# A change to a kernel

A Trainium2 kernel in raw Bass. Each change is traced through the code before it is run; then its result is given, and at the end why.

## The inputs

From the reference program:

~~~python
D_MODEL = 1024
BATCH = 1
SEQ = 256
DEPTH = 2
ATTN_HEADS = 8
ATTN_HEAD_DIM = 64
ATTN_WIDTH = ATTN_HEADS * ATTN_HEAD_DIM
IDX_HEADS = 4
IDX_HEAD_DIM = 64
MAX_TOPK = 256
Q_BLOCK = 128
HGRN_HEADS = 4
HGRN_KEY_DIM = 128
HGRN_VAL_DIM = 128
HGRN_F_WIDTH = HGRN_HEADS * HGRN_KEY_DIM
HGRN_WIDTH = HGRN_HEADS * HGRN_VAL_DIM
HGRN_CHUNK = 64
D_FF = -(-8 * D_MODEL // (3 * 256)) * 256
ROPE_THETA = 10000.0
EPS = 1e-6
IN_WIDTHS = (ATTN_WIDTH, ATTN_WIDTH, ATTN_WIDTH,
             IDX_HEADS * IDX_HEAD_DIM, IDX_HEAD_DIM, IDX_HEADS,
             HGRN_F_WIDTH, HGRN_F_WIDTH, HGRN_WIDTH, HGRN_WIDTH,
             D_MODEL, D_MODEL)
D_IN = sum(IN_WIDTHS)
DEPTH_2 = 1
D_MIX = D_MODEL
ATTN_WIDTH_2 = D_MIX // 2
HEAD_DIM = 64
N_HEADS = ATTN_WIDTH_2 // HEAD_DIM
CONV_WIDTH = D_MIX - ATTN_WIDTH_2
CONV_GROUPS = CONV_WIDTH // HEAD_DIM
CONV_K = 31
D_IN_2 = 3 * ATTN_WIDTH_2 + N_HEADS + 2 * CONV_WIDTH
D_FF_2 = int(math.ceil((8 * D_MODEL / 3) / 256) * 256)
def setup_inputs(seed=0):
    out = dict(first_inputs(seed))
    for name, value in second_inputs(seed + 1).items():
        if name != "x":
            out[name + "_2"] = value
    return out
def setup_inputs(seed=0):
    import zlib
    import numpy as np
    out = dict(_drawn_inputs(seed))
    spreads = {}
    factors = {'norm_mix': 4.07,
     'norm_ffn': 4.4,
     'q_norm': 8.0,
     'k_norm': 8.0,
     'hgrn_norm': 8.0,
     'hgrn_lower_bound': 6.234,
     'conv_b_2': 64.0,
     'conv_ln_g_2': 37.312,
     'conv_ln_b_2': 200.0,
     'mix_pre_g_2': 13.019,
     'mix_post_g_2': 34.224,
     'ffn_pre_g_2': 27.312,
     'ffn_post_g_2': 36.6,
     'ada_b_2': 4.0}
    for name, (base, spread) in spreads.items():
        noise = np.random.default_rng([zlib.crc32(name.encode()), seed]).standard_normal(out[name].shape)
        drawn = base * np.exp(spread * noise) if base else spread * noise
        out[name] = __import__('jax').numpy.asarray(drawn.astype(out[name].dtype))
    for name, factor in factors.items():
        out[name] = (out[name] * factor).astype(out[name].dtype)
    return out
~~~

## The kernel

This version passes the check below. Parts that the changes do not touch are left out, as marked.

~~~python
import math
from contextlib import ExitStack
import numpy as np
import concourse.bass as bass
from concourse import mybir
F32 = mybir.dt.float32
F32R = mybir.dt.float32r
I32 = mybir.dt.int32
U8 = mybir.dt.uint8
ALU = mybir.AluOpType
ACT = mybir.ActivationFunctionType
AX = mybir.AxisListType.X
P = 128
D = 1024
T = 256
NT = T // P
KC = D // P
DH = 64
H = 8
# ... lines 20 to 23 left out
FF = 2816
FS = FF // 256
CONV_K = 31
SCALE = DH ** -0.5
# ... lines 28 to 33 left out
SPL = 3
UC = 256
# ... lines 36 to 41 left out
CCOLS = {"ident": (0, 128), "vis": (128, 256), "inv": (384, 32), "eps": (416, 1)}
# ... lines 43 to 56 left out
def plan_units():
    units = []
    for b in range(2):
        units += [("tw", b, "ix" + str(j), W_IQ, UC + IKW) for j in range(2)]
        for name, w, kind, n in (("aq", W_AQ, "tw", 2), ("ak", W_AK, "tw", 2), ("av", W_AV, "tw", 2),
                                 ("hf", W_HF, "fm", 2), ("hq", W_HQ, "fm", 2), ("hg", W_HG, "fm", 2),
                                 ("ga", W_GA, "fm", 2), ("hi", W_HI, "tw", 2)):
# ... lines 64 to 68 left out
        units += ffn_units(b)
    for name, w, kind in (("gate0", V_GATE, "fm"), ("val0", V_VAL, "fm"), ("f", V_F, "fm"),
                          ("gate1", V_GATE + UC, "fm"), ("val1", V_VAL + UC, "fm"),
# ... lines 72 to 83 stand in the diff
ADA_STEPS = sorted(set(ADA_STEP))
ADA_GROUPS = [[j for j in range(ADA_LAYER) if ADA_STEP[j] == i] for i in ADA_STEPS]
# ... lines 86 to 90 left out
for _m in range(len(UNITS)):
    LANDED.append((LANDED[_m - RAW] if _m >= RAW else 0) + 16 * dmas_of(_m))
# ... lines 93 to 99 stand in the diff
    kind, b, name = u[:3]
    if kind == "up":
# ... lines 102 to 109 stand in the diff
        if u[0] == "gate" and u[1] < 2 and u[2] == 0:
# ... lines 111 to 118 stand in the diff
        if u[0] == "tw" and e:
# ... lines 120 to 129 stand in the diff
                if bank in last:
                    free.append(last[bank])
                bank = (bank + 1) % 4
# ... lines 133 to 136 left out
BANKS, MOD_FREE = plan_banks()
def build(nc, a, out):
    base = (nc.sbuf_base + 31) // 32 * 32
    def at(name, shape, dt, off_kb):
        return nc.alloc_sbuf_tensor_at(name, shape, dt, offset=base + int(off_kb * 1024))[:]
    raw = [at(f"raw{i}", [P, 2048], F32, 8 * i) for i in range(RAW)]
    wh = [at(f"w_hi{i}", [P, 2048], F32R, 48 + 8 * i) for i in range(SPL)]
    wl = [at(f"w_lo{i}", [P, 2048], F32R, 72 + 8 * i) for i in range(SPL)]
    xT = at("xT", [P, KC, T], F32, 96)
    hh = at("h_hi", [P, KC, T], F32R, 104)
    hl = at("h_lo", [P, KC, T], F32R, 112)
    hn = at("h_norm", [P, KC, T], F32, 120)
# ... lines 149 to 151 left out
    rs = at("rstd", [P, T], F32, 198)
# ... lines 153 to 188 left out
    ya_h = at("ya_hi", [P, 4, T], F32R, 175)
    ya_l = at("ya_lo", [P, 4, T], F32R, 179)
# ... lines 191 to 204 left out
    sg = [at(f"silu_g{i}", [P, 512], F32, 183 + 2 * i) for i in range(2)]
    gu = at("gu", [P, 512], F32, 187)
    gu_h = [at(f"gu_hi{i}", [P, 2, T], F32R, 189 + 2 * i) for i in range(2)]
    gu_l = [at(f"gu_lo{i}", [P, 2, T], F32R, 193 + 2 * i) for i in range(2)]
# ... lines 209 to 211 left out
    yc_h = at("conv_out_hi", [P, 4, T], F32R, 148)
    yc_l = at("conv_out_lo", [P, 4, T], F32R, 155)
    sgate = at("conv_gate", [P, 2, T], F32, 192)
    lfa = at("f_abs", [8, T], F32, 152)
# ... lines 216 to 224 stand in the diff
        t = nc.alloc_sbuf_tensor_at(name, shape, dt, offset=top[0])[:]
# ... lines 226 to 231 left out
    ones = small("ones", [P, P])
# ... lines 233 to 242 left out
    mx = small("row_max", [P, NT, H])
    den = small("row_sum", [P, NT, H])
    cact = small("c_act", [P, KC])
    mod = small("mod", [P, 6, KC])
    gain = small("gain2", [P, 4, KC])
    flat_mod = mod.rearrange("p j c -> p (j c)")
    ones_r = at("ones_r", [P, P], F32R, 142)
    rs_t = small("rstd_of_token", [P, NT])
    sbias = at("shift_product", [P, 2, 2], F32, 146)
    assert top[0] <= nc.sbuf_usable_end, top[0] - nc.sbuf_usable_end
    ident = con[:, 0:P]
    vis = con[:, CCOLS["vis"][0]:CCOLS["vis"][0] + 256]
    inv = con[:, CCOLS["inv"][0]:CCOLS["inv"][0] + 32]
    eps = con[:, CCOLS["eps"][0]:CCOLS["eps"][0] + 1]
# ... lines 257 to 259 left out
    S = [nc.alloc_psum_tensor(f"stream{i}", [P, 512], F32)[:] for i in range(4)]
    A = [nc.alloc_psum_tensor(f"steps{i}", [P, 512], F32)[:] for i in range(4)]
    sem = nc.alloc_semaphore
    class Event:
        def __init__(self, name, n=1):
            self.sem, self.n, self.seen = sem(name), n, 0
        def at(self, b, i=0):
            return self.sem, b * self.n + i + 1
        def upto(self, b):
            return self.sem, (b + 1) * self.n
# ... lines 270 to 272 left out
        def step(self):
            self.count += 1
            self.last = (self.sem, self.count)
            return self.sem, 1
        def mark(self, event):
            event.seen += 1
            self.last = (event.sem, event.seen)
            return event.sem, 1
    landed = [sem(f"raw_landed{i}") for i in range(RAW)]
    ada_landed = [sem(f"ada_landed{i}") for i in range(2)]
    split_hi, split_lo, unit_done = sem("split_hi"), sem("split_lo"), sem("unit_done")
    def lo_at(m):
        return split_lo, m + 1
    ada_summed, ada_done = sem("ada_summed"), sem("ada_done")
    evac = {"act": sem("evac_by_act"), "dve": sem("evac_by_dve")}
# ... lines 288 to 291 left out
    n_sq, n_ms, n_rs, n_hn, n_hi, n_lo = (Event(n, k) for n, k in (
        ("norm_squares", 4), ("norm_sum", 1), ("norm_rstd", 1), ("norm_out", 4), ("norm_hi", 4), ("norm_lo", 4)))
    n_fold, p_fold = Event("norm_squares_folded", 4), Event("post_squares_folded", 4)
    p_sq, p_ms, p_rs = Event("post_squares", 4), Event("post_sum"), Event("post_rstd")
    x_hi, x_lo, n_rt, rt_set = Event("x_gained_hi", 4), Event("x_gained_lo", 4), Event("rstd_turned"), Event("rstd_of_token_set")
    sg_silu, d_part = Event("gate_silu_set", 2), Event("down_part", 3)
    x_new = Event("x_updated", 4)
    y_copied = Event("y2_copied", 4)
# ... lines 300 to 305 stand in the diff
    gains_set, ones_rounded = Event("gains_set"), Event("ones_rounded")
    sh_hi, sh_lo, v_sig, g_silu = (Event(n) for n in ("shift_hi", "shift_lo", "value_gate_set", "shifted_silu_set"))
    i_rot, i_t, iT_set = Event("index_rotated", 2), Event("index_transposed", 2), Event("index_T_set", 2)
# ... lines 309 to 312 left out
    a_lg, a_mx, a_ex, a_pt, a_pte, a_pv, a_y, a_yt, a_hi, a_lo = (Event(n, k) for n, k in (
        ("logits", 8), ("row_max_set", 2), ("probs_set", 2), ("probs_transposed", 6), ("probsT_set", 6),
        ("attended", 2), ("y_scaled", 2), ("y_transposed", 2), ("ya_hi_set", 2), ("ya_lo_set", 2)))
    r_k, r_m, r_lv, r_o, r_sq, r_var, r_rs, r_y, r_hi, r_lo, r_free, r_copy = (
        Event(n, k) for n, k in (
            ("keys_set", 1), ("decayed", 8),
            ("pair_products", 10), ("recurrence_out", 2), ("o_squares", 2), ("o_sum", 2), ("o_rstd", 2),
            ("yh_set", 1), ("yh_hi_set", 1), ("yh_lo_set", 1), ("pairs_taken", 5), ("blocks_copied", 3)))
# ... lines 321 to 326 left out
    f_gu, f_hi, f_lo = Event("gu_set", FS), Event("gu_hi_set", FS), Event("gu_lo_set", FS)
    evac["gu"] = f_gu.sem
    c_diag, c_tap, c_pe = Event("diagonals_set", 4), Event("last_chunk_summed"), Event("last_chunk_set")
    c_rows, v_set = Event("cum_rows_set"), Event("values_set")
    c_f, c_cum, c_conv, c_ms, c_mu, c_cen, c_sq, c_var, c_rs, c_aff, c_act, c_hi, c_lo = (
        Event(n, k) for n, k in (
            ("f_parts", 1), ("cum_set", 1), ("conv_set", 1), ("conv_sum", 1), ("conv_mean", 1),
            ("conv_centred", 1), ("conv_squares", 1), ("conv_var", 1), ("conv_rstd", 1), ("conv_affine", 4),
            ("conv_silu", 4), ("conv_hi_set", 4), ("conv_lo_set", 4)))
    def name_of(m):
        return UNITS[m][2]
# ... lines 338 to 352 stand in the diff
    def level_bank(i):
        return A[LEVEL_BANK[i]].rearrange("p (c q) -> p c q", c=RH)
# ... lines 355 to 370 left out
    def load(sp, m):
        slot, done = raw[m % RAW], landed[m % RAW]
        if m >= RAW:
            sp.wait_ge(*lo_at(m - RAW))
        kind, b, name, c, w = UNITS[m]
        if kind == "merge":
# ... lines 377 to 384 stand in the diff
            src = {"tm": "w_in", "tw": "w_in", "fm": "w_in", "out": "w_out", "gate": "w_ffn_in", "up": "w_ffn_in"}[kind]
            if b == 2:
                src = {"w_in": "w_in_2", "w_out": "w_o_2", "w_ffn_in": "w_ffn_in_2"}[src]
            ks = slice(0, KC) if kind != "tw" else slice(0, 4) if first_half(UNITS[m]) else slice(4, 8)
            sp.dma_start(slot[:, 0:held(m)].rearrange("p (k n) -> p k n", n=w),
                         block_cols(a[src], 0 if b == 2 else b, c, w)[:, ks, :]).then_inc(done, 16)
# ... lines 391 to 413 left out
    def _(pe):
        cur = [0]
        def three(dst, w_h, w_l, x_h, x_l, start, stop):
            pe.matmul(dst, w_h, x_h, start=start, stop=False, skip_group_check=True)
            pe.matmul(dst, w_h, x_l, start=False, stop=False, skip_group_check=True)
            return pe.matmul(dst, w_l, x_h, start=False, stop=stop, skip_group_check=True)
# ... lines 420 to 428 left out
        def first_merges(b):
# ... lines 430 to 432 left out
            for i in range(2):
                pe.wait_ge(*lo_at(m + i))
                for e, c in BANKS[m + i][1]:
                    pe.wait_ge(evac[e], c)
                merge_half(m + i, 0).then_inc(m_half.sem, 1)
# ... lines 438 to 450 stand in the diff
                lo = lo.rearrange("p (k n) -> p k n", k=n_k)
                pe.wait_ge(*lo_at(m))
                for e, c in BANKS[m][1]:
                    pe.wait_ge(evac[e], c)
# ... lines 455 to 473 left out
                elif kind == "tw":
                    k0 = 0 if first_half(UNITS[m]) else 4
                    for t, k in in_order(NT, 4):
# ... lines 477 to 480 left out
                        pe.matmul(dst, h_l[:, k0 + k, ts], hi[:, k, :], start=False, stop=False)
                        mm = pe.matmul(dst, h_h[:, k0 + k, ts], lo[:, k, :], start=False, stop=k0 + k == KC - 1)
                elif kind == "merge":
# ... lines 484 to 498 stand in the diff
                    pe.wait_ge(*f_lo.at(b, name))
                    for n in range(KC):
                        for k in range(2):
                            ws = (slice(None), k, slice(P * n, P * n + P))
# ... lines 503 to 505 left out
                        if name == FS - 1 and n in (1, 3, 5):
                            mm.then_inc(d_part.sem, 1)
                else:
                    for n, k in in_order(w // P, KC):
# ... lines 510 to 517 stand in the diff
                                   k == 0 and (n == 0 or own or not by_pair), k == KC - 1)
                        if between and n and k % 2:
                            between(k // 2)
                mm.then_inc(unit_done, 1)
# ... lines 522 to 546 left out
        def norm_sum(ni):
# ... lines 548 to 550 left out
            mm.then_inc(n_ms.sem, 1)
        def square_sum(ni, j):
            pe.wait_ge(*n_sq.at(ni, j))
            for k in (2 * j, 2 * j + 1):
# ... lines 555 to 565 stand in the diff
            return {2 * j: [x_lo.at(ni, j)] for j in pairs}
        def transposes(dst_banks, src, ev, chunks):
# ... lines 568 to 573 left out
        def attend(b, qt, free):
            n_s = P * (qt + 1)
            qs = slice(P * qt, P * qt + P)
            B = A
# ... lines 578 to 616 left out
        def last_chunk():
# ... lines 618 to 620 left out
            for j in range(CONV_K):
# ... lines 622 to 624 left out
                    pe.wait_ge(*c_diag.at(0, j // 8))
# ... lines 626 to 682 stand in the diff
            stream(1)
            pe.wait_ge(*n_rs.at(2 * b + 1))
            stream(3)
            stream(2, normed(2 * b + 1))
            for i in range(2, FS):
                if i - 2 in ADA_STEPS:
                    modulation(b, ADA_STEPS.index(i - 2))
                stream(3 if i < FS - 1 else 2)
# ... lines 691 to 830 left out
        first = attend(2, 0, [evacuated(unit(2, "k1"))])
# ... lines 832 to 843 left out
        next(second)
# ... lines 845 to 866 stand in the diff
        lane = Lane("act_lane")
        cur = [0]
# ... lines 869 to 872 left out
        def f(out_, in_, func, **kw):
            return act.activation(out_, in_, func, **kw)
# ... lines 875 to 882 left out
        def step():
            cur[0] += 1
        def split_ahead():
            split(cur[0] - 1 + SPL)
        def tick(n=1):
            for _ in range(n):
                step()
                split_ahead()
        def here():
            return cur[0] - 1
# ... lines 893 to 897 left out
        def b2(m):
            return bank(m).rearrange("p (c t) -> p c t", c=2)
        def rstd(dst, src, n, ev_in, ev_out, load=True):
            if load:
                act.preload_act_table_set("natural_log_exp_and_others")
            act.wait_ge(*ev_in)
            f(dst, src, ACT.Ln, scale=1.0 / n, bias=eps[0:dst.shape[0], :]).then_inc(*lane.step())
            act.wait_ge(*lane.last)
            f(dst, dst, ACT.Exp, scale=-0.5).then_inc(*lane.mark(ev_out))
        def shift_hi(i):
            f(xs_h[:, :, T:T + 2], mod[:, 3 * i, :].unsqueeze(2).broadcast_to([P, KC, 2]), ACT.Copy).then_inc(*lane.mark(sh_hi))
        def shifted_in(dst, m, func, event):
            act.wait_ge(*evacuated(m))
            for c in range(2):
                ins = f(dst[:, c, :], dst[:, c, :], func, bias=sbias[:, 0, c:c + 1])
                ins.then_inc(*(lane.mark(event) if c else lane.step()))
        def gained_hi(ni, g, j):
            dst = xg_h if ni < 4 else xs_h[:, :, 0:T]
            for k in (2 * j, 2 * j + 1):
                ins = f(dst[:, k, :], xT[:, k, :], ACT.Copy, scale=g(k))
                ins.then_inc(*(lane.mark(x_hi) if k % 2 else lane.step()))
        def square(ni, j):
            f(hn[:, 2 * j:2 * j + 2, :], xT[:, 2 * j:2 * j + 2, :], ACT.Square).then_inc(*lane.mark(n_sq))
        def normed_hi(ni):
            for j in range(4):
                act.wait_ge(*n_hn.at(ni, j))
                if ni < 4:
                    f(hh[:, 2 * j:2 * j + 2, :], hn[:, 2 * j:2 * j + 2, :], ACT.Copy).then_inc(*lane.mark(n_hi))
                else:
# ... lines 927 to 963 stand in the diff
            act.wait_ge(*a_mx.at(b, qt))
            for h in range(H):
                scale = qsc[:, H * qt + h:H * qt + h + 1] if b < 2 else SCALE
                ins = f(pr[:, h, 0:n_s], pr[:, h, 0:n_s], ACT.Exp, scale=scale, bias=mx[:, qt, h:h + 1],
                        accum_out=den[:, qt, h:h + 1])
# ... lines 969 to 983 left out
            src = (B[3] if qt == 0 else B[1]).rearrange("p (c q) -> p c q", c=4)
            f(ya_h[:, :, P * qt:P * qt + P], src, ACT.Copy).then_inc(*lane.mark(a_hi))
            yield
# ... lines 987 to 1000 stand in the diff
                    f(sg[i % 2], sg[i % 2], ACT.Silu).then_inc(*lane.mark(sg_silu))
                    if i == 0:
                        normed_hi(2 * b + 1)
                else:
                    unit_in()
                    if i >= 2:
                        act.wait_ge(*f_gu.at(b, i - 2))
                    f(sg[i % 2], bank(here()), ACT.Silu).then_inc(*emptied())
                tick()
                act.wait_ge(*f_gu.at(b, i))
                if i >= 2:
# ... lines 1012 to 1020 stand in the diff
# ... lines 1021 to 1023 left out
                        f(ada_h[:, j % 4, :], ada_sum[:, j % 4, :], ACT.Copy).then_inc(ada_hi, 1)
# ... lines 1025 to 1027 left out
        def wide_evac(dst, c=0):
# ... lines 1029 to 1252 left out
        f(lfa, z, ACT.Abs, bias=bf).then_inc(*lane.step())
        act.wait_ge(*lane.last)
        f(lfa, lfa, ACT.Exp, scale=-1.0).then_inc(*lane.step())
        act.wait_ge(*lane.last)
        f(lfa, lfa, ACT.Ln, bias=1.0).then_inc(*lane.mark(c_f))
# ... lines 1258 to 1267 left out
        for i, dst in enumerate((qa, ka)):
# ... lines 1269 to 1277 left out
        first, second = attend(2, 0), attend(2, 1)
# ... lines 1279 to 1287 left out
        next(first)
        next(second)
# ... lines 1290 to 1321 stand in the diff
        cur = [0]
        tt, ts_, stt = dve.tensor_tensor, dve.tensor_scalar, dve.scalar_tensor_tensor
# ... lines 1324 to 1333 left out
        def step():
            cur[0] += 1
        def split_ahead(behind=(0,)):
            for n in behind:
                split(cur[0] - 1 + SPL - n)
        def tick(n=1):
            for _ in range(n):
                step()
                split_ahead()
        def here():
            return cur[0] - 1
# ... lines 1345 to 1349 left out
        def fold(j, squares, done):
            dve.wait_ge(*squares)
            tt(hn[:, 2 * j, :], hn[:, 2 * j, :], hn[:, 2 * j + 1, :], ALU.add).then_inc(*lane.mark(done))
        def shift_lo(i):
            dve.wait_ge(*sh_hi.at(i))
            tt(xs_l[:, :, T:T + 2], mod[:, 3 * i, :].unsqueeze(2).broadcast_to([P, KC, 2]),
               xs_h[:, :, T:T + 2].bitcast(F32), ALU.subtract).then_inc(*lane.mark(sh_lo))
        def shifted_evac(dst, i, done):
            unit_in()
            for c in range(2):
                tt(dst[:, c, :], bank(here(), c)[:, 0:T], rs, ALU.mult).then_inc(*lane.step())
            for c in range(2):
                ins = dve.tensor_copy(sbias[:, i, c:c + 1], bank(here(), c)[:, T:T + 1])
                ins.then_inc(*(emptied() if c and done else lane.step()))
        def gained_lo(ni, g, j):
            hi, lo = (xg_h, xg_l) if ni < 4 else (xs_h[:, :, 0:T], xs_l[:, :, 0:T])
            dve.wait_ge(*x_hi.at(ni, j))
            for k in (2 * j, 2 * j + 1):
                ins = stt(lo[:, k, :], xT[:, k, :], g(k), hi[:, k, :].bitcast(F32), ALU.mult, ALU.subtract)
                ins.then_inc(*(lane.mark(x_lo) if k % 2 else lane.step()))
# ... lines 1370 to 1376 left out
        def normalise(ni, g, shift=None):
            def low(j):
                dve.wait_ge(*n_hi.at(ni, j))
                if shift:
                    for k in (2 * j, 2 * j + 1):
                        ins = stt(hl[:, k, :], hn[:, k, :], shift(k), hh[:, k, :].bitcast(F32), ALU.add, ALU.subtract)
                        ins.then_inc(*(lane.mark(n_lo) if k % 2 else lane.step()))
                    return
                tt(hl[:, 2 * j:2 * j + 2, :], hn[:, 2 * j:2 * j + 2, :], hh[:, 2 * j:2 * j + 2, :].bitcast(F32),
                   ALU.subtract).then_inc(*lane.mark(n_lo))
            dve.wait_ge(*n_rs.at(ni))
            for k in range(KC):
                ins = stt(hn[:, k, :], xT[:, k, :], g(k), rs, ALU.mult, ALU.mult)
                ins.then_inc(*(lane.mark(n_hn) if k % 2 else lane.step()))
                if k % 2 and k > 1:
                    low(k // 2 - 1)
            low(3)
# ... lines 1394 to 1476 left out
        def attend(b, qt, bias):
            n_s = P * (qt + 1)
            B = A
# ... lines 1480 to 1543 left out
        def feed_forward(b):
            if b < 2:
                dve.wait_ge(*cact_set.at(0))
# ... lines 1547 to 1557 stand in the diff
                        dve.wait_ge(*n_rs.at(2 * b + 1))
                    scaled_evac(sg[i % 2].rearrange("p (c t) -> p c t", c=2))
# ... lines 1560 to 1562 left out
                if late:
                    dve.wait_ge(*sg_silu.at(b, i))
# ... lines 1565 to 1586 stand in the diff
                tt(gu_l[i % 2].rearrange("p c t -> p (c t)"), gu,
                          gu_h[i % 2].rearrange("p c t -> p (c t)").bitcast(F32), ALU.subtract).then_inc(*lane.mark(f_lo))
# ... lines 1589 to 1600 left out
        def mixer(b):
# ... lines 1602 to 1737 left out
            for j in range(4):
# ... lines 1739 to 1743 left out
                tt(x, A[j], x, ALU.add).then_inc(*lane.mark(x_new))
                if j:
                    gained_lo(2 * b + 2, next_gain, j - 1)
# ... lines 1747 to 1764 stand in the diff
            tt(m, b0, b1, ALU.max).then_inc(*lane.step())
            dve.wait_ge(*lane.last)
            tt(lbt[:, 0, :], b0, m, ALU.subtract).then_inc(*lane.step())
            tt(lbt[:, 1, :], b1, m, ALU.subtract).then_inc(*lane.mark(lb_max))
# ... lines 1769 to 1878 left out
        first, second = (attend(2, qt, vis[:, T - P * (qt + 1):T]) for qt in range(NT))
# ... lines 1880 to 1900 left out
        dve.wait_ge(*c_rs.at(0))
        for c in range(4):
            stt(cv[:, c, :], cv[:, c, :], pc("ln_g", c), rs, ALU.mult, ALU.mult).then_inc(*lane.mark(c_aff))
# ... lines 1904 to 1933 stand in the diff
        return np.ascontiguousarray(x).reshape(-1, P).T
# ... lines 1935 to 1937 left out
    parts = [cols(i[n]) for n in ("norm_mix", "norm_ffn", "hgrn_norm", "hgrn_lower_bound", "mix_pre_g_2",
# ... lines 1939 to 1980 left out
~~~

## The check

Each version is built for the chip and then run in the instruction-level simulator with its race detector on. The run must end, and the outputs must be finite and agree with the reference within bounds. A version can fail by a data race, a semaphore race, a deadlock, NaN or inf, wrong values, a read of memory that it has not written, or a refusal by the build. The simulator fills memory that was never written with NaN and refuses most reads of bytes that still belong to an earlier tile.

## Change 1, to the kernel above

~~~diff
--- before.py
+++ after.py
@@ -72,12 +72,12 @@
                           ("q0", V_Q, "fm"), ("q1", V_Q + UC, "fm"), ("k0", V_K, "fm"), ("k1", V_K + UC, "fm"),
                           ("v0", V_V, "tm"), ("v1", V_V + UC, "tm")):
         units.append((kind, 2, name, w, UC if name != "f" else P))
-    units += [("out", 2, j, UC * j, UC) for j in range(4)]
+    units += [("tout", 2, j, 0, 0) for j in range(4)]
     units += ffn_units(2)
     return units
 UNITS = plan_units()
 U0 = {b: min(n for n, u in enumerate(UNITS) if u[1] == b) for b in range(3)}
-UOUT = {b: min(n for n, u in enumerate(UNITS) if u[:2] == ("out", b)) for b in range(3)}
+UOUT = {b: min(n for n, u in enumerate(UNITS) if u[0] in ("out", "tout") and u[1] == b) for b in range(3)}
 UFF = {b: min(n for n, u in enumerate(UNITS) if u[:2] == ("gate", b)) for b in range(3)}
 ADA_LAYER = 12
 ADA_STEP = (1, 2, 3, 3, 4, 5, 5, 6, 6, 7, 8, 8)
@@ -93,7 +93,7 @@
 def scaled_after(u):
     return u[1] < 2 and (u[2] in ("ix0", "ix1", "aq0", "aq1", "ak0", "ak1") or u[0] in ("gate", "up") and u[2] < 2)
 def shifted(u):
-    return u[1] == 2 and (u[2] in ("gate0", "val0") or u[0] in ("gate", "up") and u[2] == 0)
+    return u[1] == 2 and u[2] in ("gate0", "val0")
 def first_half(u):
     return u[0] == "tw" and u[2][-1] == "0"
 def evac_engine(u):
@@ -102,8 +102,7 @@
         return "gu"
     if kind == "merge" or (kind == "out" and b < 2) or (kind == "gate" and scaled_after(u)) or name in ("val0", "val1", "f") or shifted(u):
         return "dve"
-    return None if kind == "down" or first_half(u) else "act"
-TURN_FREE = []
+    return None if kind in ("down", "tout") or first_half(u) else "act"
 def plan_banks():
     count, bank, last, out, free_at = {"act": 0, "dve": 0, "gu": 0}, 0, {}, [], []
     for u in UNITS:
@@ -111,8 +110,6 @@
             free_at.append(last[3])
             last[3] = ("mod", len(ADA_GROUPS) * (u[1] + 1))
         e = evac_engine(u)
-        if u[:3] == ("gate", 2, 2):
-            TURN_FREE.append(last[3])
         banks, free = [], []
         if e:
             count[e] += 1
@@ -120,10 +117,8 @@
             banks = out[-1][0]
             for x in banks:
                 last[x] = (e, count[e])
-        elif e or first_half(u):
+        elif e or first_half(u) or u[0] == "tout":
             for _ in range(2 if u[0] in ("merge", "tw") or shifted(u) else 1):
-                if bank == 3 and u[0] in ("gate", "up") and u[1] == 2 and u[2] >= 2:
-                    bank = 0
                 if bank == 3 and u[0] in ("gate", "up") and u[1] < 2:
                     bank = 0
                 banks.append(bank)
@@ -216,9 +211,10 @@
     lfm = at("f_min", [8, T], F32, 153)
     y2 = at("y2", [P, KC, T], F32, 128)
     ytmp = at("y2_term", [P, 2, T], F32, 136)
-    yg = at("y_gained", [P, 4, 512], F32, 128)
-    x_tm = at("x_tm", [P, 4, 512], F32, 144)
-    gain_row = at("gain_row", [P, 2, 512], F32, 152)
+    x_tm = at("x_tm", [P, 4, 512], F32, 128)
+    yg = at("y_gained", [P, 4, 512], F32, 136)
+    gain_row = [at("mixer_gain_row", [P, 2, 512], F32, 144), at("ffn_gain_row", [P, 2, 512], F32, 152)]
+    xn = at("x_tm_normed", [P, 4, 512], F32, 167)
     gain_diag = at("gain_diagonal", [P, KC, P], F32, 160)
     top = [base + 199 * 1024]
     def small(name, shape, dt=F32):
@@ -300,6 +296,8 @@
     x2_new = Event("x2_updated", 4)
     g_diag, g_row, g_set = Event("gain_diagonals_set"), Event("gain_rows", 2), Event("gain_rows_set", 2)
     x_turned, x_set, o_sq2, o_rs2 = Event("x_turned", 4), Event("x_tm_set", 4), Event("out_squares", 4), Event("out_rstd", 2)
+    x_scaled = Event("x_tm_scaled_by_act")
+    p_part, x_rs, x_norm, h_turned = Event("out_part", 3), Event("x_tm_rstd", 2), Event("x_tm_normed_set", 2), Event("h_turned", 4)
     ada_hi, ada_lo = sem("ada_hi"), sem("ada_lo")
     ada_read = Event("modulation_read", len(ADA_GROUPS))
     evac["mod"] = ada_read.sem
@@ -338,15 +336,18 @@
     def unit(b, name):
         return next(m for m, u in enumerate(UNITS) if u[1] == b and u[2] == name and u[0] in ("tm", "tw", "fm"))
     def ncols(m):
-        return {"down": UC, "merge": UC}.get(UNITS[m][0], UNITS[m][4])
+        return {"down": UC, "merge": UC, "tout": UC}.get(UNITS[m][0], UNITS[m][4])
     def held(m):
-        return 2048 if UNITS[m][0] in ("down", "merge") else (4 if UNITS[m][0] == "tw" else KC) * ncols(m)
+        return 2048 if UNITS[m][0] in ("down", "merge", "tout") else (4 if UNITS[m][0] == "tw" else KC) * ncols(m)
     def bank(m, i=0):
         return S[BANKS[m][0][i]]
     def evacuated(m):
         return evac[evac_engine(UNITS[m])], BANKS[m][2]
     HEAD_ORDER = (0, 2, 1, 3, 4, 6, 5, 7)
     conv_bank = bank(UOUT[2] + 3)
+    turn_bank = [bank(UOUT[2] + j) for j in range(3)]
+    row_bank = [turn_bank[1:3], [turn_bank[2], conv_bank]]
+    sum_x, rest_x, rs_x = den[:, 0, 4:8], den[:, 1, 2:4], mx[:, 0, 0:2]
     def logit_bank(B, h):
         c = (h // 2) % 2
         return B[h % 2 + 2 * (h // 4)][:, T * c:T * c + T]
@@ -377,8 +378,8 @@
             half = slot.rearrange("p (k n) -> p k n", n=UC)
             sp.dma_start(half[:, 0:4, :], block_cols(a["w_proj_attn"], b, c, w)).then_inc(done, 16)
             sp.dma_start(half[:, 4:8, :], block_cols(a["w_proj_hgrn"], b, c, w)).then_inc(done, 16)
-        elif kind == "down":
-            src = a["w_ffn_out"][b] if b < 2 else a["w_ffn_out_2"][0]
+        elif kind in ("down", "tout"):
+            src = a["w_ffn_out"][b] if b < 2 else a["w_ffn_out_2"][0] if kind == "down" else a["w_o_2"][0]
             sp.dma_start(slot.rearrange("p (k n) -> p k n", n=D),
                          src.rearrange("(k p) n -> p k n", p=P)[:, 2 * name:2 * name + 2, :]).then_inc(done, 16)
         else:
@@ -438,13 +439,22 @@
             pe.wait_ge(*r_lo.at(b))
             for i in range(2):
                 merge_half(m + i, 1).then_inc(unit_done, 1)
+        def turned(hi, lo, x_h, x_l, k0, first, part):
+            for j in range(4):
+                ts, ws = slice(P * (j // 2), P * (j // 2) + P), slice(512 * (j % 2), 512 * (j % 2) + 512)
+                for k in range(2):
+                    mm = three(A[j], x_h[:, k0 + k, ts], x_l[:, k0 + k, ts], hi[:, k, ws], lo[:, k, ws], first and k == 0,
+                               part is not None and k == 1)
+                if part and j < 3:
+                    mm.then_inc(part.sem, 1)
+            return mm
         def stream(count, before=None, between=None):
             for _ in range(count):
                 m = cur[0]
                 cur[0] += 1
                 kind, b, name, _, _ = UNITS[m]
                 w = ncols(m)
-                n_k = {"down": 2, "tw": 4}.get(kind, KC)
+                n_k = {"down": 2, "tout": 2, "tw": 4}.get(kind, KC)
                 hi = wh[m % SPL][:, 0:held(m)]
                 lo = wl[m % SPL][:, 0:held(m)]
                 hi = hi.rearrange("p (k n) -> p k n", k=n_k)
@@ -484,15 +494,12 @@
                     for half in range(2):
                         mm = merge_half(m, half)
                 elif kind == "down" and b == 2:
-                    g_h, g_l = gu_h[name % 2], gu_l[name % 2]
                     pe.wait_ge(*f_lo.at(b, name))
-                    for j in range(4):
-                        ts, ws = slice(P * (j // 2), P * (j // 2) + P), slice(512 * (j % 2), 512 * (j % 2) + 512)
-                        for k in range(2):
-                            mm = three(A[j], g_h[:, k, ts], g_l[:, k, ts], hi[:, k, ws], lo[:, k, ws], name == 0 and k == 0,
-                                       name == FS - 1 and k == 1)
-                        if name == FS - 1 and j < 3:
-                            mm.then_inc(d_part.sem, 1)
+                    mm = turned(hi, lo, gu_h[name % 2], gu_l[name % 2], 0, name == 0, d_part if name == FS - 1 else None)
+                elif kind == "tout":
+                    y_h, y_l, k0 = (ya_h, ya_l, 2 * name) if name < 2 else (yc_h, yc_l, 2 * name - 4)
+                    pe.wait_ge(*(a_lo.upto(2) if name < 2 else c_lo.at(0, k0 + 1)))
+                    mm = turned(hi, lo, y_h, y_l, k0, name == 0, p_part if name == 3 else None)
                 elif kind == "down":
                     ready(0)
                     g_h, g_l = gu_h[name % 2], gu_l[name % 2]
@@ -510,8 +517,6 @@
                         ready(k)
                         ws = (slice(None), k, slice(P * n, P * n + P))
                         x_h, x_l, kk = h_h, h_l, k
-                        if kind == "out" and b == 2:
-                            x_h, x_l, kk = (ya_h, ya_l, k) if k < 4 else (yc_h, yc_l, k - 4)
                         own = shifted(UNITS[m])
                         dst = bank(m, n)[:, 0:T + 2] if own else bank(m)[:, T * n:T * n + T]
                         mm = three(dst, hi[ws], lo[ws], x_h[:, kk, :], x_l[:, kk, :],
@@ -555,11 +560,6 @@
                 mm = pe.matmul(A[0][:, 0:T], ones, hn[:, k, :], start=k == 0, stop=k == KC - 1)
             if j == 3:
                 mm.then_inc(n_ms.sem, 1)
-        def post_sum(i):
-            for j in range(4):
-                pe.wait_ge(*p_fold.at(i, j))
-                mm = pe.matmul(A[0][:, 0:T], ones, hn[:, 2 * j, :], start=j == 0, stop=j == 3)
-            mm.then_inc(p_ms.sem, 1)
         def normed(ni, pairs=range(4)):
             return {2 * j: [n_lo.at(ni, j)] for j in pairs}
         def gained(ni, pairs=range(4)):
@@ -626,57 +626,41 @@
                 mm = pe.matmul(conv_bank[:, 0:T], diag[j], upad[:, 3, j:j + T], start=j == 0, stop=j == CONV_K - 1)
             mm.then_inc(c_tap.sem, 1)
             yield
-        def out_block(m, k, n, x_h, x_l, kk):
-            ws = (slice(None), k, slice(P * n, P * n + P))
-            hi = wh[m % SPL].rearrange("p (k n) -> p k n", k=KC)
-            lo = wl[m % SPL].rearrange("p (k n) -> p k n", k=KC)
-            return three(bank(m)[:, T * n:T * n + T], hi[ws], lo[ws], x_h[:, kk, :], x_l[:, kk, :], k == 0 and n == 0,
-                         k == KC - 1)
-        def first_outs():
-            m = cur[0]
-            cur[0] += SPL
-            pe.wait_ge(*a_lo.upto(2))
-            for i in range(SPL):
-                pe.wait_ge(*lo_at(m + i))
-                for e, c in BANKS[m + i][1]:
-                    pe.wait_ge(evac[e], c)
-                for n in range(2):
-                    for k in range(4):
-                        out_block(m + i, k, n, ya_h, ya_l, k)
-            for i in range(SPL):
-                for k in range(4):
-                    if i == 0:
-                        pe.wait_ge(*c_lo.at(0, k))
-                    for n in range(2):
-                        mm = out_block(m + i, 4 + k, n, yc_h, yc_l, k)
-                mm.then_inc(unit_done, 1)
-        def gain_rows():
-            pe.wait_ge(*g_diag.at(0))
+        def gain_rows(i):
+            pe.wait_ge(*g_diag.at(i))
+            if i == 0:
+                pe.wait_ge(*x_set.at(0, 2))
             for c in range(KC):
-                mm = pe.matmul(A[2 + c // 4][:, P * (c % 4):P * (c % 4) + P], ones, gain_diag[:, c, :], start=True, stop=True)
+                mm = pe.matmul(row_bank[i][c // 4][:, P * (c % 4):P * (c % 4) + P], ones, gain_diag[:, c, :], start=True, stop=True)
                 if c % 4 == 3:
                     mm.then_inc(g_row.sem, 1)
         def turn_x(j):
-            if j == 0:
-                pe.wait_ge(evac[TURN_FREE[0][0]], TURN_FREE[0][1])
+            if j < 3:
+                for e, c in BANKS[UOUT[2] + j][1]:
+                    pe.wait_ge(evac[e], c)
             else:
-                pe.wait_ge(*x_set.at(0, j - 1))
-            pe.wait_ge(*x2_new.at(0, 3))
+                pe.wait_ge(*x_set.at(0, 0))
             for c in range(4):
-                mm = pe.transpose(S[3][:, P * c:P * c + P], xT[:, 4 * (j % 2) + c, P * (j // 2):P * (j // 2) + P], ident)
+                mm = pe.transpose(turn_bank[j % 3][:, P * c:P * c + P], xT[:, 4 * (j % 2) + c, P * (j // 2):P * (j // 2) + P],
+                                  ident)
             mm.then_inc(x_turned.sem, 1)
+        def turn_h(t):
+            pe.wait_ge(*x_norm.at(0, t))
+            if t:
+                pe.wait_ge(*x_scaled.at(0))
+            for k in range(KC):
+                mm = pe.transpose(A[k // 2][:, T * (k % 2) + P * t:T * (k % 2) + P * t + P],
+                                  xn[:, 2 * t + k // 4, P * (k % 4):P * (k % 4) + P], ident)
+                if t and k % 2:
+                    mm.then_inc(h_turned.sem, 1)
         def feed_forward(b):
             if b == 2:
-                pe.wait_ge(*sh_lo.at(1))
-                stream(1, gained(5), between=lambda j: square_sum(5, j))
+                turn_h(0)
+                turn_h(1)
+                stream(1, normed(5))
                 stream(1)
-                stream(2, normed(5))
-                pe.wait_ge(*g_set.upto(0))
-                stream(2)
-                for i in range(1, FS - 1):
-                    if 2 <= i < 6:
-                        turn_x(i - 2)
-                    stream(3)
+                pe.wait_ge(*g_set.upto(1))
+                stream(3 * FS - 2)
                 return
             stream(1, gained(2 * b + 1))
             norm_sum(2 * b + 1)
@@ -845,22 +829,23 @@
         next(taps)
         next(taps)
         next(second)
+        for j in range(3):
+            turn_x(j)
         pe.wait_ge(*c_pe.at(0))
         pe.wait_ge(*c_conv.at(0))
         for k in range(4):
             mm = pe.matmul(conv_bank[:, T:2 * T], ones, cv[:, k, :], start=k == 0, stop=k == 3)
         mm.then_inc(c_ms.sem, 1)
         next(second)
+        turn_x(3)
         pe.wait_ge(*c_sq.at(0))
         for k in range(4):
             mm = pe.matmul(conv_bank[:, 0:T], ones, scr[:, k, :], start=k == 0, stop=k == 3)
         mm.then_inc(c_var.sem, 1)
         next(second)
-        first_outs()
-        pe.wait_ge(*c_rs.at(0))
-        stream(1)
-        post_sum(0)
-        gain_rows()
+        gain_rows(0)
+        stream(4)
+        gain_rows(1)
         feed_forward(2)
     @block.scalar
     def _(act):
@@ -927,37 +912,61 @@
                     for k in (2 * j, 2 * j + 1):
                         ins = f(hh[:, k, :], hn[:, k, :], ACT.Identity, bias=mod[:, 3 * (ni - 4), k:k + 1])
                         ins.then_inc(*(lane.mark(n_hi) if k % 2 else lane.step()))
-        def gain_evac(i):
-            act.wait_ge(*g_row.at(0, i))
-            f(gain_row[:, i, :], A[2 + i], ACT.Copy).then_inc(*lane.mark(g_set))
-        def out_rstd():
-            ss, rest = den[:, 0, 0:4], den[:, 1, 0:2]
+        def diagonal_gains(i):
+            for c in range(KC):
+                ins = f(gain_diag[:, c, :], ident, ACT.Copy, scale=gain[:, 2 + i, c:c + 1])
+                ins.then_inc(*(lane.mark(g_diag) if c == KC - 1 else lane.step()))
+        def rows_in(i):
+            for n in range(2):
+                act.wait_ge(*g_row.at(i, n))
+                f(gain_row[i][:, n, :], row_bank[i][n], ACT.Copy).then_inc(*lane.mark(g_set))
+        def x_turned_in(j):
+            act.wait_ge(*x_turned.at(0, j))
+            f(x_tm[:, j, :], turn_bank[j % 3], ACT.Copy).then_inc(*lane.mark(x_set))
+        def row_factor(dst, sums, rest, t, event):
+            act.wait_ge(*lane.last)
+            f(rest[:, t:t + 1], sums[:, 2 * t:2 * t + 1], ACT.Identity, scale=1.0 / D, bias=eps).then_inc(*lane.step())
+            act.wait_ge(*lane.last)
+            f(dst[:, t:t + 1], sums[:, 2 * t + 1:2 * t + 2], ACT.Ln, scale=1.0 / D, bias=rest[:, t:t + 1]).then_inc(*lane.step())
+            act.wait_ge(*lane.last)
+            f(dst[:, t:t + 1], dst[:, t:t + 1], ACT.Exp, scale=-0.5).then_inc(*lane.mark(event))
+        def out_squares(j, ready):
+            act.wait_ge(*ready)
+            f(hn[:, 2 * j:2 * j + 2, :].rearrange("p c t -> p (c t)"), A[j], ACT.Square, accum_out=den[:, 0, j:j + 1])\
+                .then_inc(*lane.mark(o_sq2))
+        def out_factor(t):
+            row_factor(rs_t, den[:, 0, 0:4], den[:, 1, 0:2], t, o_rs2)
+        def x_squares(j):
+            act.wait_ge(*x2_new.at(0, j))
+            f(hn[:, 2 * j:2 * j + 2, :].rearrange("p c t -> p (c t)"), x_tm[:, j, :], ACT.Square, accum_out=sum_x[:, j:j + 1])\
+                .then_inc(*lane.step())
+        def mixer_out():
+            end = (unit_done, UOUT[2] + 4)
+            act.preload_act_table_set("natural_log_exp_and_others")
+            out_squares(0, p_part.at(0, 0))
+            out_squares(1, p_part.at(0, 1))
+            out_factor(0)
+            out_squares(2, p_part.at(0, 2))
+            x_squares(0)
+            out_squares(3, end)
+            out_factor(1)
+            x_squares(1)
+            row_factor(rs_x, sum_x, rest_x, 0, x_rs)
+            x_squares(2)
+            x_squares(3)
+            row_factor(rs_x, sum_x, rest_x, 1, x_rs)
+            act.wait_ge(*lane.last)
+            f(xn[:, 2, :], x_tm[:, 2, :], ACT.Copy, scale=rs_x[:, 1:2]).then_inc(*lane.mark(x_scaled))
+            for j in range(4):
+                act.wait_ge(*n_hn.at(5, j))
+                f(hh[:, 2 * j:2 * j + 2, :], hn[:, 2 * j:2 * j + 2, :], ACT.Copy).then_inc(*lane.mark(n_hi))
+            rows_in(1)
+        def final_out():
             act.preload_act_table_set("natural_log_exp_and_others")
             for j in range(4):
-                t = j // 2
-                act.wait_ge(*(d_part.at(2, j) if j < 3 else (unit_done, len(UNITS))))
-                f(hn[:, 2 * j:2 * j + 2, :].rearrange("p c t -> p (c t)"), A[j], ACT.Square, accum_out=ss[:, j:j + 1])\
-                    .then_inc(*lane.mark(o_sq2))
-                act.wait_ge(*lane.last)
-                if j % 2 == 0:
-                    f(rest[:, t:t + 1], ss[:, j:j + 1], ACT.Identity, scale=1.0 / D, bias=eps).then_inc(*lane.step())
-                else:
-                    f(rs_t[:, t:t + 1], ss[:, j:j + 1], ACT.Ln, scale=1.0 / D, bias=rest[:, t:t + 1]).then_inc(*lane.step())
-                    act.wait_ge(*lane.last)
-                    f(rs_t[:, t:t + 1], rs_t[:, t:t + 1], ACT.Exp, scale=-0.5).then_inc(*lane.mark(o_rs2))
-        def post(i, src):
-            for j in range(4):
-                ins, ready, ev = src(j)
-                if j == 3:
-                    act.preload_act_table_set("natural_log_exp_and_others")
-                act.wait_ge(*ready)
-                f(hn[:, 2 * j:2 * j + 2, :], ins, ACT.Square).then_inc(*lane.mark(p_sq))
-                f(y2[:, 2 * j:2 * j + 2, :], ins, ACT.Copy).then_inc(*(ev or lane.mark(y_copied)))
-                if ev:
-                    lane.last = (ev[0], BANKS[UOUT[2] + j][2])
-                    if j < 3:
-                        tick()
-            rstd(rs, A[0][:, 0:T], D, p_ms.at(i), p_rs, load=False)
+                out_squares(j, d_part.at(2, j) if j < 3 else (unit_done, len(UNITS)))
+                if j % 2:
+                    out_factor(j // 2)
         def attend(b, qt):
             n_s = P * (qt + 1)
             B = A
@@ -987,14 +996,9 @@
         def feed_forward(b):
             if b < 2:
                 f(ones_r, ones, ACT.Copy).then_inc(*lane.mark(ones_rounded))
-            if b == 2:
-                rstd(rs, A[0][:, 0:T], D, n_ms.at(5), n_rs, load=False)
-                normed_hi(5)
             for i in range(FS):
                 tick()
-                if shifted(UNITS[here()]):
-                    shifted_in(sg[i].rearrange("p (c t) -> p c t", c=2), here(), ACT.Silu, g_silu)
-                elif scaled_after(UNITS[here()]):
+                if scaled_after(UNITS[here()]):
                     if i == 0:
                         rstd(rs, A[0][:, 0:T], D, n_ms.at(2 * b + 1), n_rs)
                     act.wait_ge(*evacuated(here()))
@@ -1012,9 +1016,6 @@
                     act.wait_ge(unit_done, UFF[b] + 3 * (i - 2) + 5)
                 f(gu_h[i % 2].rearrange("p c t -> p (c t)"), gu, ACT.Copy).then_inc(f_hi.sem, 1)
                 lane.last = f_hi.at(b, i)
-                if b == 2 and 3 <= i < 7:
-                    act.wait_ge(*x_turned.at(0, i - 3))
-                    f(x_tm[:, i - 3, :], S[3], ACT.Copy).then_inc(*lane.mark(x_set))
                 if b < 2 and i - 1 in ADA_STEPS:
                     for j in ADA_GROUPS[ADA_STEPS.index(i - 1)]:
                         n = ADA_LAYER * b + j + 1
@@ -1290,32 +1291,29 @@
         act.wait_ge(*c_tap.at(0))
         f(cv[:, 3, :], conv_bank[:, 0:T], ACT.Identity, bias=pc("conv_b", 3)).then_inc(*lane.mark(c_pe))
         next(second)
+        for j in range(3):
+            x_turned_in(j)
+        act.wait_ge(*gains_set.at(1))
         act.wait_ge(*c_ms.at(0))
         f(rs, conv_bank[:, T:2 * T], ACT.Copy, scale=1.0 / 512).then_inc(*lane.mark(c_mu))
         act.wait_ge(*c_cen.at(0))
         f(scr, cv, ACT.Square).then_inc(*lane.mark(c_sq))
+        x_turned_in(3)
+        diagonal_gains(0)
         rstd(rs, conv_bank[:, 0:T], 512, c_var.at(0), c_rs)
         next(second)
+        rows_in(0)
         for c in range(4):
             act.wait_ge(*c_aff.at(0, c))
             f(cv[:, c, :], cv[:, c, :], ACT.Silu, bias=pc("ln_b", c)).then_inc(*lane.mark(c_act))
             act.wait_ge(*lane.last)
             f(yc_h[:, c, :], cv[:, c, :], ACT.Copy).then_inc(*lane.mark(c_hi))
-        act.wait_ge(*gains_set.at(1))
-        for c in range(KC):
-            ins = f(gain_diag[:, c, :], ident, ACT.Copy, scale=gain[:, 3, c:c + 1])
-            ins.then_inc(*(lane.mark(g_diag) if c == KC - 1 else lane.step()))
-        post(0, lambda j: (b2(UOUT[2] + j), (unit_done, UOUT[2] + j + 1), (evac["act"], 1)))
-        shift_hi(1)
-        for j in range(4):
-            act.wait_ge(*x2_new.at(0, j))
-            gained_hi(5, lambda k: gain[:, 1, k:k + 1], j)
-            square(5, j)
-            if j in (1, 2):
-                gain_evac(j - 1)
+        diagonal_gains(1)
+        tick(3)
+        mixer_out()
         tick()
         feed_forward(2)
-        out_rstd()
+        final_out()
     @block.vector
     def _(dve):
         lane = Lane("dve_lane")
@@ -1547,11 +1545,6 @@
             for i in range(FS):
                 step()
                 late = scaled_after(UNITS[here()])
-                shift = shifted(UNITS[here()])
-                if shift:
-                    dve.wait_ge(*n_rs.at(5))
-                    shifted_evac(sg[i].rearrange("p (c t) -> p c t", c=2), 0, True)
-                    normalise(5, lambda k: gain[:, 1, k:k + 1], lambda k: mod[:, 3, k:k + 1])
                 split_ahead()
                 if late:
                     if i == 0:
@@ -1565,22 +1558,13 @@
                     s3 = sg[i % 2].rearrange("p (c t) -> p c t", c=2)
                     tt(s3, s3, rs.unsqueeze(1).broadcast_to([P, 2, T]), ALU.mult).then_inc(*lane.step())
                     dve.wait_ge(*lane.last)
-                elif not shift:
+                else:
                     dve.wait_ge(evac["act"], BANKS[here() - 1][2])
                 unit_in()
                 if i:
                     dve.wait_ge(*f_hi.at(b, i - 1))
                     dve.wait_ge(*f_lo.at(b, i - 1))
-                if shift:
-                    g3 = gu.rearrange("p (c t) -> p c t", c=2)
-                    shifted_evac(g3, 1, False)
-                    dve.wait_ge(*lane.last)
-                    dve.wait_ge(*g_silu.at(0))
-                    for c in range(2):
-                        ins = stt(g3[:, c, :], g3[:, c, :], sbias[:, 1, c:c + 1], sg[i][:, T * c:T * c + T], ALU.add, ALU.mult)
-                        ins.then_inc(*(lane.mark(f_gu) if c else lane.step()))
-                else:
-                    tt(gu, bank(here()), sg[i % 2], ALU.mult).then_inc(*lane.mark(f_gu))
+                tt(gu, bank(here()), sg[i % 2], ALU.mult).then_inc(*lane.mark(f_gu))
                 dve.wait_ge(*f_hi.at(b, i))
                 if i >= 2:
                     dve.wait_ge(unit_done, UFF[b] + 3 * (i - 2) + 5)
@@ -1747,18 +1731,6 @@
             gained_lo(2 * b + 2, next_gain, 3)
             squares_folded(2 * b + 2)
             split_ahead()
-        def post(i, g):
-            dve.wait_ge(*p_rs.at(i))
-            for c in range(KC):
-                if c % 2 == 0 and c:
-                    dve.wait_ge(*lane.last)
-                stt(ytmp[:, c % 2, :], y2[:, c, :], g(c), rs, ALU.mult, ALU.mult).then_inc(*lane.step())
-                if c % 2:
-                    dve.wait_ge(*lane.last)
-                    x = xT[:, c - 1:c + 1, :]
-                    tt(x, x, ytmp, ALU.add).then_inc(*lane.mark(x2_new))
-                    if i == 0 and c > 1:
-                        gained_lo(5, lambda k: gain[:, 1, k:k + 1], c // 2 - 1)
         def setup_lb():
             b0, b1 = pc("lb", 0, 4), pc("lb", 4, 4)
             m = lbt[:, 3, :]
@@ -1904,30 +1876,50 @@
         for c in range(4):
             dve.wait_ge(*c_hi.at(0, c))
             tt(yc_l[:, c, :], cv[:, c, :], yc_h[:, c, :].bitcast(F32), ALU.subtract).then_inc(*lane.mark(c_lo))
-        for j in range(4):
-            if j < 3:
-                tick()
-            fold(j, p_sq.at(0, j), p_fold)
-        shift_lo(1)
-        post(0, lambda c: gain[:, 2, c:c + 1])
-        gained_lo(5, lambda k: gain[:, 1, k:k + 1], 3)
-        tick()
-        feed_forward(2)
-        dve.wait_ge(*x_set.upto(0))
-        def gained_out(j):
-            dve.wait_ge(*o_sq2.at(0, j))
-            tt(yg[:, j, :], A[j], gain_row[:, j % 2, :], ALU.mult).then_inc(*lane.step())
+        def gained_out(i, j):
+            dve.wait_ge(*g_set.at(i, j % 2))
+            dve.wait_ge(*o_sq2.at(i, j))
+            tt(yg[:, j, :], A[j], gain_row[i][:, j % 2, :], ALU.mult).then_inc(*lane.step())
             return lane.last
-        def finished(j, gained):
-            dve.wait_ge(*o_rs2.at(0, j // 2))
+        def finished(i, j, gained):
+            dve.wait_ge(*o_rs2.at(i, j // 2))
             dve.wait_ge(*gained)
             stt(x_tm[:, j, :], yg[:, j, :], rs_t[:, j // 2:j // 2 + 1], x_tm[:, j, :], ALU.mult, ALU.add)\
                 .then_inc(*lane.mark(x2_new))
-        parts = [gained_out(j) for j in range(3)]
-        finished(0, parts[0])
-        parts.append(gained_out(3))
+        tick(2)
+        step()
+        dve.wait_ge(*x_set.upto(0))
+        parts = [gained_out(0, 0), gained_out(0, 1)]
+        for j in range(2):
+            finished(0, j, parts[j])
+        parts += [gained_out(0, 2), gained_out(0, 3)]
+        for j in range(2, 4):
+            finished(0, j, parts[j])
+        dve.wait_ge(*x_rs.at(0, 0))
+        for j in range(2):
+            ins = ts_(xn[:, j, :], x_tm[:, j, :], rs_x[:, 0:1], None, ALU.mult)
+            ins.then_inc(*(lane.mark(x_norm) if j else lane.step()))
+        dve.wait_ge(*x_rs.at(0, 1))
+        dve.wait_ge(*lane.last)
+        ts_(xn[:, 3, :], x_tm[:, 3, :], rs_x[:, 1:2], None, ALU.mult).then_inc(*lane.mark(x_norm))
+        for j in range(5):
+            if j < 4:
+                dve.wait_ge(*h_turned.at(0, j))
+                for k in (2 * j, 2 * j + 1):
+                    ins = ts_(hn[:, k, :], A[j][:, T * (k % 2):T * (k % 2) + T], gain[:, 1, k:k + 1], mod[:, 3, k:k + 1],
+                              ALU.mult, ALU.add)
+                    ins.then_inc(*(lane.mark(n_hn) if k % 2 else lane.step()))
+            if j:
+                dve.wait_ge(*n_hi.at(5, j - 1))
+                tt(hl[:, 2 * j - 2:2 * j, :], hn[:, 2 * j - 2:2 * j, :], hh[:, 2 * j - 2:2 * j, :].bitcast(F32), ALU.subtract)                    .then_inc(*lane.mark(n_lo))
+        split_ahead()
+        tick()
+        feed_forward(2)
+        parts = [gained_out(1, j) for j in range(3)]
+        finished(1, 0, parts[0])
+        parts.append(gained_out(1, 3))
         for j in range(1, 4):
-            finished(j, parts[j])
+            finished(1, j, parts[j])
     ctx.close()
 def _params(i):
     def cols(x):
~~~

### Trace

1. Hunks in order.
- Plan: four layer-2 "out" units become "tout" (row blocks of `w_o_2`, output in `A[0..3]`). `UOUT`, `shifted` and `evac_engine` follow, and the bank-3 skip goes.
- Buffers: `x_tm` moves to 128 KiB, `yg` to 136, `gain_row` to 144 and 152; `xn` is new at 167.
- Five new events; `turn_bank`, `row_bank`, `sum_x`, `rest_x` and `rs_x` are views.
- Loads, PE `turned`, `gain_rows(i)`, `turn_x`, `turn_h`; `first_outs` and `post_sum` go.
- ACT: `mixer_out`, `row_factor`, `final_out`, earlier `diagonal_gains(0)`.
- DVE: `gained_out(i, j)`, `finished`, the normalisation from `A`, and a plain gate 0.

2. Weights. `held` gives 2048 = 2 x 1024, matching `[:, 2*name:2*name+2, :]` with n = D. For name 2, `k0 = 2*name-4 = 0`, the first conv chunk, held in rows 512 and up, which are k = 4, 5. Name 3 waits `c_lo.at(0, 3)`, value 4. `first and k == 0` starts each of the four banks once; `stop` falls on name 3, k = 1. The layout is token tile j//2, columns 512*(j%2).

3. Are the S banks free? The four touts take one bank each, b0 to b0+3, with `e` None, so `last` keeps the earlier evacuations, and `turn_x(0..2)` waits on exactly those. `turn_x(3)` reuses b0 after `x_set.at(0, 0)`. `gain_rows(0)` writes b0+1 and b0+2 after `x_set` = 3. `gain_rows(1)` writes b0+2 and `conv_bank` after `g_diag` = 2, which ACT marks after `rows_in(0)` and after its variance read.
The gates follow: gate0 gets b0, up0 b0+1, gate1 b0+2, up1 b0+3. Could gate1 overwrite a gain row before ACT copies it? `pe.wait_ge(*g_set.upto(1))`, value 4, stands before it. The count 1 + 1 + 31 equals 33 units. Gate0 waits `normed(5)`, which needs ACT copies issued after all the reads of b0 and b0+1.

4. Is `gain_diag` rewritten too early? `diagonal_gains(1)` follows `rows_in(0)`, whose second wait is `g_row` = 2, incremented by the c = 7 matmul. PE matmuls complete in order per the Trainium skill's TensorE page, so all eight reads are over.

5. Bank ownership in A. Tout 0 waits `a_lo.upto(2)`, after attention's last readers. Then ACT squares `A[j]` after `p_part` or `unit_done`, and DVE reads the same bank only after `o_sq2.at(0, j)`. The Trainium skill's PSUM page makes two engines on one bank a collision, reads included; this wait closes it. `turn_h(0)` writes all four banks after `x_norm` = 1, and DVE marks that after both `finished` pairs, which waited on all four `yg` products. `turn_h(1)` touches the same banks, and DVE does not read until `h_turned`, set per bank only on t = 1. While DVE reads `A[0]`, PE may be writing `A[1]`, another bank.

6. Transpose indices. For t = 1, k = 5: source `xn[:, 3, 128:256]`, features 640 to 767; destination `A[2][:, 384:512]`. DVE reads k = 5 from `A[2][:, 256:512]`. They agree. The result is x*rs*gain[1] + mod[3], the same formula as the removed path.

7. The ACT/DVE handshake by hand. ACT: squares 0 and 1, factor 0, square 2, then `x_squares(0)` needs `x2_new` = 1. DVE has products 0 and 1 from `o_sq2` = 2 and `o_rs2` = 1, so it marks 1 and 2. ACT then does square 3, giving `o_sq2` = 4, and factor 1; DVE completes products 2 and 3 and marks 3 and 4. ACT `x_squares(1)` and `x_rs` = 1 need only `x2_new` = 2. No circle is formed.

8. Same-engine hazards. `row_factor` waits `lane.last` before every dependent read. For factor 1 that is `o_sq2` = 4, covering both sums. The ACT rewrite of `hn` in `x_squares(3)` follows that wait too. DVE's write of `hn` waits `h_turned`, hence `x_norm` = 2, hence `x_rs` = 2, marked after all the squares. `x_scaled` covers `xn[:, 2]`; `rs_x` is waited before its use as a scale. `den` columns 0-3 and 4-7 are disjoint, as are the rest columns.

9. Split pacing. ACT ticks 3 + 1, as before. DVE does `tick(2)`, `step()`, `split_ahead()`, `tick()`: splits UOUT+3, +4, +5, +6. Is tout 3 starved? Its low part comes from DVE's first tick, before DVE waits on `o_sq2`. up0 is UOUT+5, split after the hidden-state work, which depends on neither up0 nor gate0. Hence no deadlock.

10. Counts. `n_hn`, `n_hi` and `n_lo` each get four marks for ni = 5, so `at(5, j)` holds. `x2_new` still reaches 4 and then 8, `o_sq2` 8, `o_rs2` 4, `g_set` 4. ACT evacuation loses the four outs and gains gate0 in both plan and body. Removed waits on `n_rs.at(5)`, `p_rs` and `x_hi` at 5 have no remaining reader printed.

11. SBUF. `gain_row[1]` occupies 152-156 and `yc_l` 155-159. Does `rows_in(1)` destroy live conv output? It waits `g_row` 3 and 4, issued behind `stream(4)`, so the `yc_l` reads are over. `gain_row[0]`, 144-148, covers `sbias` at 146, used only by the early gate0/val0 evacuation. `yg` at 136-144 ends where the row begins; `ones_r` at 142 belongs to b < 2. `xn` at 167-175 stops at `ya_h`. `x_tm` at 128 and `gain_diag` at 160 are now written while the second query tile and the conv statistics run; allocations that might share those bytes are left out.

12. `gains_set.at(1)` now stands before `c_ms` on ACT. DVE's marking line is left out, so its place relative to `c_mu` is unseen. `x_turned_in(3)` waits on PE's middle `next(second)`, which already preceded `c_var`, on which ACT waited, so this adds no new dependency on later ACT work.

13. Weighing: no printed line gives a fault. The riskiest new access is the PE rewriting `A` in `turn_h`, closed by `x_norm` and `x_scaled`; next is the earlier `x_tm` and `gain_diag` writes, whose neighbours are unseen. If those fail, a race would be the first sign. The forecast is a pass.

Verdict before the run: it passes the check (chance of passing: 74 in 100).

### Result

The version passed the check. It also gave the right result on a Trainium2 chip.

## Why change 1 passed

A near version failed with a data race:

~~~text
PsumBankConflict: PSUM bank conflict (core 0): Activation READ(steps0) and the earlier DVE READ(steps0) both use PSUM bank 4, partitions 0-31, and nothing orders them: the earlier instruction is DVE instruction #1237 and engine Activation is only synchronized with DVE instructions through #1235.
[cut]
~~~

From that version to this one:

~~~diff
--- before.py
+++ after.py
@@ -959,9 +959,6 @@
             f(xn[:, 2, :], x_tm[:, 2, :], ACT.Copy, scale=rs_x[:, 1:2]).then_inc(*lane.mark(x_scaled))
             for j in range(4):
-                act.wait_ge(*h_turned.at(0, j))
-                for k in (2 * j, 2 * j + 1):
-                    ins = f(hh[:, k, :], A[j][:, T * (k % 2):T * (k % 2) + T], ACT.Identity, scale=gain[:, 1, k:k + 1],
-                            bias=mod[:, 3, k:k + 1])
-                    ins.then_inc(*(lane.mark(n_hi) if k % 2 else lane.step()))
+                act.wait_ge(*n_hn.at(5, j))
+                f(hh[:, 2 * j:2 * j + 2, :], hn[:, 2 * j:2 * j + 2, :], ACT.Copy).then_inc(*lane.mark(n_hi))
             rows_in(1)
         def final_out():
@@ -1906,13 +1903,14 @@
         dve.wait_ge(*lane.last)
         ts_(xn[:, 3, :], x_tm[:, 3, :], rs_x[:, 1:2], None, ALU.mult).then_inc(*lane.mark(x_norm))
-        for j in range(4):
-            dve.wait_ge(*h_turned.at(0, j))
-            for k in (2 * j, 2 * j + 1):
-                ts_(hn[:, k, :], A[j][:, T * (k % 2):T * (k % 2) + T], gain[:, 1, k:k + 1], mod[:, 3, k:k + 1], ALU.mult, ALU.add)\
-                    .then_inc(*lane.step())
-            dve.wait_ge(*lane.last)
-            dve.wait_ge(*n_hi.at(5, j))
-            tt(hl[:, 2 * j:2 * j + 2, :], hn[:, 2 * j:2 * j + 2, :], hh[:, 2 * j:2 * j + 2, :].bitcast(F32), ALU.subtract)\
-                .then_inc(*lane.mark(n_lo))
+        for j in range(5):
+            if j < 4:
+                dve.wait_ge(*h_turned.at(0, j))
+                for k in (2 * j, 2 * j + 1):
+                    ins = ts_(hn[:, k, :], A[j][:, T * (k % 2):T * (k % 2) + T], gain[:, 1, k:k + 1], mod[:, 3, k:k + 1],
+                              ALU.mult, ALU.add)
+                    ins.then_inc(*(lane.mark(n_hn) if k % 2 else lane.step()))
+            if j:
+                dve.wait_ge(*n_hi.at(5, j - 1))
+                tt(hl[:, 2 * j - 2:2 * j, :], hn[:, 2 * j - 2:2 * j, :], hh[:, 2 * j - 2:2 * j, :].bitcast(F32), ALU.subtract)                    .then_inc(*lane.mark(n_lo))
         split_ahead()
         tick()
~~~

The easiest place to break was the hidden-state evacuation after `turn_h`, where both engines need the values now in `A`. In this version only DVE reads those banks: after `h_turned`, `ts_` writes `hn` and marks `n_hn`. ACT has `act.wait_ge(*n_hn.at(5, j))` and copies `hn` in SBUF into `hh`. DVE's `tt` then waits `n_hi.at(5, j - 1)` and reads only SBUF.

In the near version both engines waited on the same `h_turned.at(0, j)` and both read `A[j]`. That event orders each engine behind PE, but not one behind the other. The message names two reads of `steps0`, which is `A[0]`, with ACT synchronized only through DVE #1235 and the other read at #1237. The pair is likely ACT's `Identity` into `hh` and DVE's `ts_` into `hn`; the message does not print the lines.

The deciding rule is in the Trainium skill's PSUM page and in the message: two engines may not use one bank and quadrant unordered, two reads included. The page measured that collision as status 1004, with mostly wrong data for colliding readers. The near version on a chip: not run.

The earlier reads of `A[j]` are kept apart by `dve.wait_ge(*o_sq2.at(i, j))`, behind ACT's square.

The trace in hindsight. The forecast was right. Step 5 came nearest: it applied the read-against-read rule to ACT's squares and DVE's products, and found DVE's later reads behind `h_turned`. It did not say that ACT stays out of `A` there and takes `hn` behind `n_hn`; step 10 only counted those marks. Step 13 ranked PE's rewrite highest, while the near run points to the two readers after it. Steps 11 and 12 left open which allocations share bytes with `x_tm` and `gain_diag`, and where `gains_set` is marked; the clean simulator run shows no fault from either, and the chip run gave the right result.

To carry over. When a change makes ACT and DVE both need a value that PE left in PSUM, check that a semaphore orders one engine's read of that bank and quadrant behind the other's, or that only one reads it and hands the value over in SBUF; a shared wait on PE's event does not order them.
